# Expert phase: gather and scatter buffers, index columns and DMA semaphores go from two parities to four slots, with gathers issued a whole round ahead

A Trainium2 kernel in raw Bass, reviewed for correctness before it was run.

## The reference

~~~python
import math
import jax, jax.numpy as jnp
from jax import lax
import numpy as np
D_MODEL = 1024
BATCH = 1
SEQ = 512
DEPTH = 1
CHUNK = 64
N_META = 16
N_HEADS = 8
HEAD_DIM = 64
ATTN_WIDTH = N_HEADS * HEAD_DIM
Q_BLOCK = 128
POOL_WINDOWS = (2, 4, 8, 16)
POOL_GROUPS = len(POOL_WINDOWS)
POOL_WIDTH = D_MODEL // 2
POOL_GROUP_DIM = POOL_WIDTH // POOL_GROUPS
N_BRANCHES = 2
Q_OFF = 0
K_OFF = Q_OFF + ATTN_WIDTH
V_OFF = K_OFF + ATTN_WIDTH
F_OFF = V_OFF + ATTN_WIDTH
P_OFF = F_OFF + N_HEADS
G_OFF = P_OFF + POOL_WIDTH
IN_WIDTH = G_OFF + N_BRANCHES * D_MODEL
N_EXPERT_GROUPS = 4
EXPERTS_PER_GROUP = 8
EXPERT_HIDDEN = 256
TOP_K_EXPERTS = 2
RMS_EPS = 1e-6
kernel_name = "hybrid_fox_pool_hiermoe_block"
def rmsnorm(x, g):
    xf = x.astype(jnp.float32)
    y = xf * lax.rsqrt(jnp.mean(xf * xf, axis=-1, keepdims=True) + RMS_EPS)
    return (y * g.astype(jnp.float32)).astype(x.dtype)
def forgetting_attention(q, k, v, fcum):
    L = q.shape[2]
    n_blocks = -(-L // Q_BLOCK)
    pad = n_blocks * Q_BLOCK - L
    q = jnp.pad(q, ((0, 0), (0, 0), (0, pad), (0, 0)))
    k = jnp.pad(k, ((0, 0), (0, 0), (0, pad), (0, 0)))
    v = jnp.pad(v, ((0, 0), (0, 0), (0, pad), (0, 0)))
    fcum = jnp.pad(fcum, ((0, 0), (0, 0), (0, pad)))
    scale = 1.0 / math.sqrt(HEAD_DIM)
    outs = []
    for i in range(n_blocks):
        lo, hi = i * Q_BLOCK, (i + 1) * Q_BLOCK
        qb, kb, vb = q[:, :, lo:hi], k[:, :, :hi], v[:, :, :hi]
        s = jnp.einsum('bhqd,bhkd->bhqk', qb, kb).astype(jnp.float32) * scale
        s = s + (fcum[:, :, lo:hi, None] - fcum[:, :, None, :hi])
        mask = jnp.arange(hi)[None, :] <= (lo + jnp.arange(Q_BLOCK))[:, None]
        s = jnp.where(mask[None, None], s, -jnp.inf)
        p = jax.nn.softmax(s, axis=-1).astype(vb.dtype)
        outs.append(jnp.einsum('bhqk,bhkd->bhqd', p, vb))
    return jnp.concatenate(outs, axis=2)[:, :, :L]
def multiscale_pool(u, w_pool, pool_scale):
    B, L, C = u.shape
    ug = u.reshape(B, L, POOL_GROUPS, POOL_GROUP_DIM)
    cs = jnp.cumsum(ug.astype(jnp.float32), axis=1)
    cs = jnp.concatenate([jnp.zeros_like(cs[:, :1]), cs], axis=1)
    hi = jnp.arange(1, L + 1)
    windows = jnp.array(POOL_WINDOWS, dtype=jnp.int32)
    lo = jnp.maximum(hi[:, None] - windows[None, :], 0)
    grp = jnp.arange(POOL_GROUPS)[None, :]
    count = (hi[:, None] - lo).astype(jnp.float32)[None, :, :, None]
    mean = (cs[:, 1:] - cs[:, lo, grp]) / count
    mixed = (mean - ug.astype(jnp.float32)).astype(u.dtype)
    y = jnp.einsum('blgc,gcd->blgd', mixed, w_pool).reshape(B, L, C)
    return y * pool_scale
def hierarchical_moe(x2, w_group, b_group, w_router, b_router, w1, w3, w2):
    T = x2.shape[0]
    g_logits = (x2 @ w_group).astype(jnp.float32) + b_group.astype(jnp.float32)
    g_prob = jax.nn.softmax(g_logits, axis=-1)
    g_top, g_idx = lax.top_k(g_prob, 1)
    e_logits = ((x2 @ w_router).astype(jnp.float32) + b_router.astype(jnp.float32)
                ).reshape(T, N_EXPERT_GROUPS, EXPERTS_PER_GROUP)
    e_sel = jnp.take_along_axis(e_logits, g_idx[:, :, None], axis=1)[:, 0]
    e_prob = jax.nn.softmax(e_sel, axis=-1)
    e_top, e_idx = lax.top_k(e_prob, TOP_K_EXPERTS)
    e_w = e_top / jnp.sum(e_top, axis=-1, keepdims=True) * g_top
    w_within = jnp.sum(jax.nn.one_hot(e_idx, EXPERTS_PER_GROUP, dtype=jnp.float32)
                       * e_w[..., None], axis=1)
    combine = (jax.nn.one_hot(g_idx[:, 0], N_EXPERT_GROUPS, dtype=jnp.float32)[:, :, None]
               * w_within[:, None, :]).astype(x2.dtype)
    y = jnp.zeros_like(x2)
    for g in range(N_EXPERT_GROUPS):
        h1 = jnp.einsum('td,edf->tef', x2, w1[g])
        h3 = jnp.einsum('td,edf->tef', x2, w3[g])
        hh = jax.nn.silu(h1) * h3 * combine[:, g, :, None]
        y = y + jnp.einsum('tef,efd->td', hh, w2[g])
    return y
def setup_inputs(seed: int = 0) -> dict:
    key = jax.random.key(seed)
    ks = jax.random.split(key, 20)
    f32 = jnp.float32
    D, G, E, F = D_MODEL, N_EXPERT_GROUPS, EXPERTS_PER_GROUP, EXPERT_HIDDEN
    nrm = lambda k, shape, fan_in: jax.random.normal(k, shape, f32) * (fan_in ** -0.5)
    return {
        "x": jax.random.normal(ks[0], (BATCH, SEQ, D), f32),
        "meta_tokens": jax.random.normal(ks[1], (N_META, D), f32),
        "norm_mix_g": 1.0 + 0.05 * jax.random.normal(ks[2], (DEPTH, D), f32),
        "w_in": nrm(ks[3], (DEPTH, D, IN_WIDTH), D),
        "b_forget": jax.random.uniform(ks[4], (DEPTH, N_HEADS), f32, 3.0, 6.0),
        "q_norm_g": 1.0 + 0.05 * jax.random.normal(ks[5], (DEPTH, HEAD_DIM), f32),
        "k_norm_g": 1.0 + 0.05 * jax.random.normal(ks[6], (DEPTH, HEAD_DIM), f32),
        "w_up_attn": nrm(ks[7], (DEPTH, ATTN_WIDTH, D), ATTN_WIDTH),
        "w_pool": nrm(ks[8], (DEPTH, POOL_GROUPS, POOL_GROUP_DIM, POOL_GROUP_DIM), POOL_GROUP_DIM),
        "pool_scale": 1.0 + 0.1 * jax.random.normal(ks[9], (DEPTH, POOL_WIDTH), f32),
        "w_up_pool": nrm(ks[10], (DEPTH, POOL_WIDTH, D), POOL_WIDTH),
        "w_out": nrm(ks[11], (DEPTH, D, D), D),
        "norm_ffn_g": 1.0 + 0.05 * jax.random.normal(ks[12], (DEPTH, D), f32),
        "w_group": nrm(ks[13], (DEPTH, D, G), D),
        "b_group": 0.01 * jax.random.normal(ks[14], (DEPTH, G), f32),
        "w_router": nrm(ks[15], (DEPTH, D, G * E), D),
        "b_router": 0.01 * jax.random.normal(ks[16], (DEPTH, G * E), f32),
        "w1": nrm(ks[17], (DEPTH, G, E, D, F), D),
        "w3": nrm(ks[18], (DEPTH, G, E, D, F), D),
        "w2": nrm(ks[19], (DEPTH, G, E, F, D), F),
    }
def reference(x, meta_tokens, norm_mix_g, w_in, b_forget, q_norm_g, k_norm_g, w_up_attn,
              w_pool, pool_scale, w_up_pool, w_out, norm_ffn_g, w_group, b_group, w_router,
              b_router, w1, w3, w2):
    B = x.shape[0]
    meta = jnp.broadcast_to(meta_tokens.astype(x.dtype)[None], (B, N_META, D_MODEL))
    h = jnp.concatenate([meta, x], axis=1)
    L = h.shape[1]
    for l in range(DEPTH):
        hn = rmsnorm(h, norm_mix_g[l])
        proj = hn @ w_in[l]
        q = rmsnorm(proj[..., Q_OFF:K_OFF].reshape(B, L, N_HEADS, HEAD_DIM), q_norm_g[l])
        k = rmsnorm(proj[..., K_OFF:V_OFF].reshape(B, L, N_HEADS, HEAD_DIM), k_norm_g[l])
        v = proj[..., V_OFF:F_OFF].reshape(B, L, N_HEADS, HEAD_DIM)
        log_f = jax.nn.log_sigmoid(proj[..., F_OFF:P_OFF].astype(jnp.float32)
                                   + b_forget[l].astype(jnp.float32))
        fcum = jnp.cumsum(log_f, axis=1).transpose(0, 2, 1)
        o = forgetting_attention(q.transpose(0, 2, 1, 3), k.transpose(0, 2, 1, 3),
                                 v.transpose(0, 2, 1, 3), fcum)
        y_attn = o.transpose(0, 2, 1, 3).reshape(B, L, ATTN_WIDTH) @ w_up_attn[l]
        y_pool = multiscale_pool(proj[..., P_OFF:G_OFF], w_pool[l], pool_scale[l]) @ w_up_pool[l]
        gates = jax.nn.sigmoid(proj[..., G_OFF:].astype(jnp.float32)).astype(h.dtype)
        gates = gates.reshape(B, L, N_BRANCHES, D_MODEL)
        merged = gates[:, :, 0] * y_attn + gates[:, :, 1] * y_pool
        h = h + merged @ w_out[l]
        hn = rmsnorm(h, norm_ffn_g[l]).reshape(B * L, D_MODEL)
        y_ffn = hierarchical_moe(hn, w_group[l], b_group[l], w_router[l], b_router[l],
                                 w1[l], w3[l], w2[l])
        h = h + y_ffn.reshape(B, L, D_MODEL)
    return h[:, N_META:]
_drawn_inputs = setup_inputs
def setup_inputs(seed=0):
    import zlib
    import numpy as np
    out = dict(_drawn_inputs(seed))
    spreads = {}
    factors = {'q_norm_g': 3.275, 'k_norm_g': 3.395, 'b_group': 3.49, 'b_router': 4.338}
    for name, (base, spread) in spreads.items():
        noise = np.random.default_rng([zlib.crc32(name.encode()), seed]).standard_normal(out[name].shape)
        drawn = base * np.exp(spread * noise) if base else spread * noise
        out[name] = __import__('jax').numpy.asarray(drawn.astype(out[name].dtype))
    for name, factor in factors.items():
        out[name] = (out[name] * factor).astype(out[name].dtype)
    return out
~~~

## The kernel before

This version passed the check below.

Parts that the change does not touch are left out, as marked.

~~~python
import concourse.bass as bass
from concourse import mybir
F32 = mybir.dt.float32
F32R = mybir.dt.float32r
I32 = mybir.dt.int32
U32 = mybir.dt.uint32
ALU = mybir.AluOpType
ACT = mybir.ActivationFunctionType
AX = mybir.AxisListType
P = 128
D = 1024
KD = D // P
SEQ = 512
NT = SEQ // P
META = 16
L = META + SEQ
HEADS, DH = 8, 64
PAIRS = HEADS // 2
AW = HEADS * DH
NG, NE = 4, 8
EXPERTS = NG * NE
F = 256
CAP = 64
BLOCKS = SEQ // CAP
WINDOWS = (2, 4, 8, 16)
EPS = 1e-6
SKIP = 65536.0
Q_OFF, K_OFF, V_OFF = 0, AW, 2 * AW
F_OFF = 3 * AW
P_OFF = F_OFF + HEADS
G_OFF = P_OFF + AW
CHUNKS = (P_OFF, V_OFF, K_OFF, Q_OFF)
CP, CV, CK, CQ = range(4)
SLOTS = 4
ROUNDS = EXPERTS // SLOTS
C_ID, C_TRI, C_TRS, C_ONE, C_MASK, C_SLOT = (P * i for i in range(6))
C_I8 = 6 * P
C_VA = C_I8 + NE
C_VB = C_VA + 2 * NT
C_HALF = C_VB + 2 * NT
C_END = C_HALF + 1
NB = len(WINDOWS)
# ... lines 43 to 74 left out
def program(nc, x, meta_tokens, norm_mix_g, w_in, b_forget, q_norm_g, k_norm_g, w_up_attn, w_pool,
# ... lines 76 to 86 left out
    hn2_rows = nc.dram_tensor("hn2_rows", [2 * SEQ, D // 2], F32).ap()
    y_rows = nc.dram_tensor("y_rows", [4 * SEQ, D // 2], F32).ap()
    nf_rows = nc.dram_tensor("nf_rows", [HEADS, L], F32).ap()
    nf_pairs = nf_rows.rearrange("(q a) s -> q (a s)", a=2)
    BASE = 16512
    KB = 1024
# ... lines 93 to 151 left out
    QT = sb("QT", [P, SEQ], 31.5)
    KT = sb("KT", [P, L], 33.5)
# ... lines 154 to 188 left out
    top = route("top", [P, NT, 8])
    topi = route("topi", [P, NT, 8], U32)
    idf = route("idf", [P, NT, 2])
    gex = route("gex", [P, NT, NG])
# ... lines 193 to 199 left out
    chosen = route("chosen", [P, NT, EXPERTS])
    rank = route("rank", [P, 2 * NT])
    cmax = route("cmax", [P, 1])
    cmaxi = route("cmaxi", [P, 1], I32)
    skip = route("skip", [P, 2, EXPERTS])
    cand = route("cand", [P, NT * EXPERTS])
    idx = route("idx", [P, 2, EXPERTS], U32)
    gslot = route("gslot", [P, EXPERTS])
    pick = sb("pick", [P, 2 * NT, EXPERTS], 74)
    pickc = sb("pickc", [P, 2 * NT, EXPERTS], 75)
    vals = sb("vals", [P, 2 * NT, 3, EXPERTS], 76)
    rank1 = sb("rank1", [P, 2 * NT, P], 43)
    xg = [sb(f"xg{b}", [P, 512], 11 + 2 * b) for b in range(2)]
    xT = [sb(f"xT{b}", [P, 512], 15 + 2 * b) for b in range(2)]
    ye = [sb(f"ye{b}", [P, 512], 19 + 2 * b) for b in range(2)]
    hh = [sb(f"hh{b}", [P, P], 23 + b / 2) for b in range(2)]
    hhT = [sb(f"hhT{b}", [P, P], 24 + b / 2) for b in range(2)]
    ex = [sb(f"ex{b}", [P, P], 25 + b / 2) for b in range(2)]
    ixg = [sb(f"ixg{b}", [P, 1], 26 + b / 32, U32) for b in range(2)]
    ixs = [sb(f"ixs{b}", [P, 1], 26.125 + b / 32, U32) for b in range(2)]
    landed_flag = sb("landed_flag", [P, 1], 26.375)
    gcol = [sb(f"gcol{b}", [P, 1], 26.25 + b / 32) for b in range(2)]
    wslot_at = (82, 159.75, 183.75, 50)
    w13 = [sb(f"w13_{s}", [P, 2, 2, 4 * F], at) for s, at in enumerate(wslot_at)]
    w2s = [sb(f"w2s_{s}", [P, 2, D], at + 16) for s, at in enumerate(wslot_at)]
    yfin = sb("yfin", [P, 2, 2, D], 82)
    ps = [nc.alloc_psum_tensor(f"ps{b}", [P, 512], F32) for b in range(8)]
    def sem(name):
        return nc.alloc_semaphore(name)
    ld_x = [sem(f"ld_x{i}") for i in range(NT)]
    ld_first = sem("ld_first")
    ld_small = sem("ld_small")
# ... lines 232 to 245 left out
    chain_v, chain_c, chain_e, chain_t = (sem(f"chain_{n}") for n in "vcet")
    chain_a, chain_g = sem("chain_a"), sem("chain_g")
    sq_sum = sem("sq_sum")
    var_ok = sem("var_ok")
# ... lines 250 to 269 left out
    pt_done, pt_ev_a, pt_ev_v = sem("pt_done"), sem("pt_ev_a"), sem("pt_ev_v")
    pv_done, o_ev, ot_done, ot_ev = sem("pv_done"), sem("o_ev"), sem("ot_done"), sem("ot_ev")
    sta_hi, sta_lo = sem("sta_hi"), sem("sta_lo")
    g_done, g_exp, g_fin = sem("g_done"), sem("g_exp"), sem("g_fin")
    br_hi, br_lo = sem("br_hi"), sem("br_lo")
    up_done, up_read, mg_hi, mg_lo = sem("up_done"), sem("up_read"), sem("mg_hi"), sem("mg_lo")
    h2_ok = sem("h2_ok")
    hn2_ok, t2_done, t2_ev, lg_done = (sem(n) for n in ("hn2_ok", "t2_done", "t2_ev", "lg_done"))
    ge_in, ge_out, pe_in, pe_out = (sem(n) for n in ("ge_in", "ge_out", "pe_in", "pe_out"))
    ch_ok, cnt_done, cnt_ok = sem("ch_ok"), sem("cnt_done"), sem("cnt_ok")
    tab_in, tab_done, tab_ok = sem("tab_in"), sem("tab_done"), sem("tab_ok")
    xg_zero = sem("xg_zero")
    ga = [sem(f"ga{b}") for b in range(2)]
    sca = [sem(f"sca{b}") for b in range(2)]
    t_done, t_ev = sem("t_done"), sem("t_ev")
    up2_done, e2_done, hh_ok = sem("up2_done"), sem("e2_done"), sem("hh_ok")
    ht_done, ht_ev = sem("ht_done"), sem("ht_ev")
    dn_done, y_ev = sem("dn_done"), sem("y_ev")
    yf_ok = sem("yf_ok")
    passed = sem("passed")
    all_landed = sem("all_landed")
    def apart(eng):
        eng.sem_inc(passed, 1)
    def bc(ap, shape):
        return ap.to_broadcast(shape)
    N_SMALL = 11
    N_MOV_B = 4 * 4
    N_STA = 2 * KD + KD
    N_RT = NG + EXPERTS
    PAIR_STEPS = 1 + 3 * NT + 2 * NT
    EXPERT_STEPS = 4
    with nc.Block() as block:
        @block.sync
        def _(sp):
# ... lines 304 to 339 left out
            with sp.Fori(1, PAIRS) as p:
                for b in range(2):
                    sp.wait_ge(sta_lo, p * 4 + (2 * b - 2))
                    sp.dma_start(land_s[b][:, :, :],
                                 win[:, :, bass.ds(p * 512 + (G_OFF + 256 * b), 256)]).then_inc(ld_s[b], 16)
                sp.wait_ge(s_read, p * NT)
                sp.dma_start(nfb_flat, nf_pairs[bass.ds(p, 1), :].to_broadcast([P, 2 * L])).then_inc(ld_nfb, 16)
            for q in range(4):
                b = q % 2
# ... lines 349 to 359 left out
            def load_expert(e, s):
                sp.dma_start(w13[s][:, 0, :, :], w1e[bass.ds(e, 1)].rearrange("o p h f -> p (o h) f")).then_inc(ld_up[s], 16)
                sp.dma_start(w13[s][:, 1, :, :], w3e[bass.ds(e, 1)].rearrange("o p h f -> p (o h) f")).then_inc(ld_up[s], 16)
                sp.dma_start(w2s[s][:, :, :], w2e[bass.ds(e, 1)].rearrange("o p j d -> p (o j) d")).then_inc(ld_dn[s], 16)
            sp.wait_ge(up_done, KD)
            for s in range(3):
# ... lines 366 to 368 left out
            load_expert(3, 3)
            def load_round(r, e0):
                for s in range(SLOTS):
                    sp.wait_ge(dn_done, e0 + (s - SLOTS + 1))
                    load_expert(sp.snap(r * SLOTS + s, min_val=0, max_val=EXPERTS - 1), s)
            with sp.Fori(1, ROUNDS) as r:
                load_round(r, r * SLOTS)
            sp.wait_ge(cnt_ok, 1)
            fullest = sp.value_load(cmaxi[0:1, 0:1], min_val=0, max_val=SEQ)
            with sp.Fori(1, BLOCKS) as blk:
                with sp.If(fullest > blk * CAP):
                    with sp.Fori(0, ROUNDS) as r:
                        load_round(r, blk * EXPERTS + r * SLOTS)
            sp.wait_ge(all_landed, 1)
            for i in range(NT):
                b = i % 2
                if i >= 2:
                    sp.wait_ge(yf_ok, i - 1)
                for k in range(2):
                    r0 = 2 * (SEQ * k + P * i)
                    sp.dma_start(yfin[:, b, k, :],
                                 y_rows[r0:r0 + 2 * P, :].rearrange("(p h) d -> p (h d)", h=2)).then_inc(ld_y[b], 16)
            for i in range(NT):
                sp.wait_ge(yf_ok, i + 1)
                sp.dma_start(out_rows[i], h2[:, i, :]).then_inc(st_out, 16)
            sp.wait_ge(st_out, 16 * NT)
        @block.gpsimd
        def _(pool):
            last_row, last_result = pool.to_reg(2 * SEQ - 1), pool.to_reg(4 * SEQ - 1)
            def gather(e, col, b, n, count, t_wait):
                if count is not None:
                    pool.wait_ge(ga[b], count)
                    pool.wait_ge(t_done, t_wait)
                    apart(pool)
                pool.tensor_copy(ixg[b][:, :], idx[:, 0, bass.ds(col, 1)]).then_inc(chain_g, 1)
                pool.wait_ge(chain_g, n)
                apart(pool)
                pool.indirect_dma_start(
                    out=xg[b][:, :], out_offset=None, in_=hn2_rows,
                    in_offset=bass.IndirectOffsetOnAxis(ap=ixg[b][:, 0:1], axis=0),
                    bounds_check=last_row, oob_is_err=False).then_inc(ga[b], 16)
            def scatter(e, col, b, n, count):
                pool.wait_ge(y_ev, e + 1)
                if count is not None:
                    pool.wait_ge(sca[b], count)
                apart(pool)
                pool.tensor_copy(ixs[b][:, :], idx[:, 1, bass.ds(col, 1)]).then_inc(chain_g, 1)
                pool.wait_ge(chain_g, n)
                apart(pool)
                pool.indirect_dma_start(
                    out=y_rows, out_offset=bass.IndirectOffsetOnAxis(ap=ixs[b][:, 0:1], axis=0),
                    in_=ye[b][:, :], in_offset=None,
                    bounds_check=last_result, oob_is_err=False).then_inc(sca[b], 16)
            def round_(r, e0, first=False, last=False):
                for s in range(SLOTS):
                    b = s % 2
                    if not (last and s == SLOTS - 1):
                        gather(e0 + (s + 1), r * SLOTS + (s + 1), 1 - b, e0 * 2 + (2 * s + 2),
                               None if first and s == 0 else e0 * 8 + 16 * ((s + 1) // 2), e0 + s)
                    end = last and s == SLOTS - 1
                    scatter(e0 + s, r * SLOTS + s, b, e0 * 2 + (2 * s + 3 - end),
                            None if first and s < 2 else e0 * 8 + 16 * (s // 2))
            pool.wait_ge(tab_ok, 1)
            pool.wait_ge(xg_zero, 1)
            for b in range(2):
                pool.wait_ge(st_hn2[b], 16 * (NT // 2))
            gather(0, 0, 0, 1, None, None)
            round_(0, 0, first=True)
            with pool.Fori(1, ROUNDS - 1) as r:
                round_(r, r * SLOTS)
            round_(ROUNDS - 1, (ROUNDS - 1) * SLOTS, last=True)
            for b in range(2):
                pool.wait_ge(sca[b], 16 * EXPERTS // 2)
            pool.wait_ge(cnt_ok, 1)
            fullest = pool.value_load(cmaxi[0:1, 0:1], min_val=0, max_val=SEQ)
            with pool.Fori(1, BLOCKS) as blk:
                with pool.If(fullest > blk * CAP):
                    e0 = blk * EXPERTS
                    pool.wait_ge(tab_ok, blk + 1)
                    gather(e0, 0, 0, e0 * 2 + 1, e0 * 8, e0)
                    with pool.Fori(0, ROUNDS - 1) as r:
                        round_(r, blk * EXPERTS + r * SLOTS)
                    round_(ROUNDS - 1, e0 + (ROUNDS - 1) * SLOTS, last=True)
                    for b in range(2):
                        pool.wait_ge(sca[b], e0 * 8 + 8 * EXPERTS)
            pool.memset(landed_flag[:, :], 0.0).then_inc(all_landed, 1)
        @block.scalar
        def _(act):
            link = Chain(act, chain_a)
            def estimate(dst, src, tmp):
                link(act.activation(tmp, src, ACT.Ln))
                act.activation(dst, tmp, ACT.Exp, scale=-0.5).then_inc(rs_est, 1)
            act.wait_ge(ld_first, 48)
            act.wait_ge(var_ok, 1)
            link(act.activation(junk[0:META, :], meta_in[:, :], ACT.Square, accum_out=ss[0:META, NT:NT + 1]))
            for i in range(NT):
                act.wait_ge(ld_x[i], 16)
# ... lines 466 to 471 left out
            act.wait_ge(ld_small, 16 * N_SMALL)
            act.activation(wf_hi[:, :, :], wf[:, :, :], ACT.Copy).then_inc(wf_h, 1)
            for n in range(2 * NT):
                i, half = n // 2, n % 2
                act.wait_ge(tp_done, n + 1)
                act.activation(hnT[0][:, 4 * half:4 * half + 4, META + P * i:META + P * (i + 1)],
                               ps[n % 4][:, :].rearrange("p (k t) -> p k t", k=4), ACT.Copy).then_inc(hi_ok, 1)
            act.wait_ge(tp_done, 2 * NT + 1)
            act.activation(hnT[0][:, :, 0:META], ps[4][:, 0:KD * META].rearrange("p (k t) -> p k t", k=KD),
                           ACT.Copy).then_inc(hi_ok, 1)
            def move_hi(n, src):
                if n >= 2:
                    c, kp = divmod(n - 2, 4)
                    if kp < 3:
                        act.wait_ge(mov_used, 3 * c + kp + 1)
                    else:
                        act.wait_ge(acc_done, NT * (c + 1))
                act.activation(mov[n % 2][0][:, :, :], src, ACT.Copy).then_inc(mov_hi, 1)
            def evacuate(c):
                for i in (0, 2):
                    act.wait_ge(acc_done, NT * c + i + 1)
                    act.activation(raw[:, c, i, :], ps[i][:, :], ACT.Copy).then_inc(acc_ev_a, 1)
            for c in range(4):
                act.wait_ge(ld_b[c], 16)
                for kp in range(4):
                    move_hi(4 * c + kp, land_b[c][:, 2 * kp:2 * kp + 2, :])
                    if kp == 0 and c > 0:
                        evacuate(c - 1)
                if c == 2:
# ... lines 501 to 505 left out
            for j in range(3):
                last = act.activation(rawm[:, j, :], ps[6][32 * j:32 * j + META, :], ACT.Copy)
            last.then_inc(meta_ev, 1)
            act.wait_ge(acc_ev_v, 8)
# ... lines 510 to 518 left out
            act.wait_ge(ld_s[0], 16)
            act.activation(sta[0][0][:, :, :], land_s[0][:, :, 0:P], ACT.Copy).then_inc(sta_hi, 1)
            def exps(n, i):
                w = META + P * (i + 1)
# ... lines 523 to 527 left out
            with act.Fori(0, PAIRS) as p:
                act.wait_ge(qk_t, p + 1)
                act.activation(QT[:, :], ps[7][:, :], ACT.Copy, scale=gain_q[:, 0:1]).then_inc(q_ev, 1)
                exps(p * NT + 1, 0)
                for i in range(NT):
                    act.wait_ge(pt_done, p * NT + (i + 1))
                    act.activation(pT[:, 0, 0:P * (i + 1)], ps[1][:, 0:P * (i + 1)], ACT.Copy)
                    act.activation(pTm[:, :, :].rearrange("p a t -> p (a t)"), ps[6][0:META, 0:2 * P],
                                   ACT.Copy).then_inc(pt_ev_a, 1)
                    if i < NT - 1:
                        exps(p * NT + (i + 2), i + 1)
                    b, s = (i + 1) % 2, (i + 1) // 2 % 2
                    if b == 0:
                        act.wait_ge(ld_s[s], p * 16 + (32 if i == NT - 1 else 16))
                    act.activation(sta[b][0][:, :, :], land_s[s][:, :, P * b:P * (b + 1)], ACT.Copy).then_inc(sta_hi, 1)
                    act.wait_ge(g_done, p * NT + (i + 1))
                    act.activation(gates[:, bass.ds(p * NT + i, 1), :].rearrange("p o t -> p (o t)"), ps[0][:, :],
                                   ACT.Exp, scale=-1.0).then_inc(g_exp, 1)
            act.wait_ge(ot_ev, PAIRS)
            act.activation(brT[0][:, 0:4, :], oT[:, :, :], ACT.Copy)
            act.activation(brT[0][:, 4:8, :], poolT[:, :, :], ACT.Copy).then_inc(br_hi, 1)
            for c in range(KD):
                n = 2 * KD + c + 1
                b, s = n % 2, n // 2 % 2
                if n < N_STA:
                    if b == 0:
                        act.wait_ge(ld_s[s], 16 * (PAIRS + 1 + (n - 2 * KD) // 4))
                    if c >= 1:
                        act.wait_ge(up_done, c)
                    act.activation(sta[b][0][:, :, :], land_s[s][:, :, P * b:P * (b + 1)], ACT.Copy).then_inc(sta_hi, 1)
                act.wait_ge(up_read, c + 1)
                act.activation(mgT[0][:, c, :], mg[c % 2][:, :], ACT.Copy).then_inc(mg_hi, 1)
            act.wait_ge(up_done, KD)
            for c in range(2):
# ... lines 562 to 572 left out
            for n in range(2 * NT):
                i = n // 2
                if n % 2 == 0:
                    act.wait_ge(hn2_ok, i + 1)
                    act.dma_start(hn2_rows[2 * P * i:2 * P * (i + 1), :].rearrange("(p h) d -> p (h d)", h=2),
                                  hn2[:, i % 2, :]).then_inc(st_hn2[i % 2], 16)
                act.wait_ge(t2_done, n + 1)
                if i >= 2:
                    act.wait_ge(lg_done, i - 1)
                act.activation(hn2T[:, i % 2, 4 * (n % 2):4 * (n % 2) + 4, :].rearrange("p k t -> p (k t)"),
                               ps[n % 4][:, :], ACT.Copy).then_inc(t2_ev, 1)
            act.wait_ge(ge_in, 1)
            act.activation(gex[:, :, :], gex[:, :, :], ACT.Exp).then_inc(ge_out, 1)
            act.wait_ge(pe_in, 1)
            act.activation(p2[:, :], p2[:, :], ACT.Exp).then_inc(pe_out, 1)
            def x_ev(e, b):
                act.wait_ge(t_done, e + 1)
                act.activation(xT[b][:, :], ps[b][:, :], ACT.Copy).then_inc(t_ev, 1)
            def round_(e0, first=False, last=False):
                for s in range(SLOTS):
                    b = s % 2
                    act.wait_ge(up2_done, e0 + (s + 1))
                    act.activation(ex[b][:, :], ps[2 + b][:, 0:P], ACT.Exp, scale=-1.0).then_inc(e2_done, 1)
                    if not (last and s == SLOTS - 1):
                        x_ev(e0 + (s + 1), 1 - b)
                    act.wait_ge(dn_done, e0 + (s + 1))
                    if not (first and s < 2):
                        act.wait_ge(sca[b], e0 * 8 + 16 * (s // 2))
                    act.activation(ye[b][:, :], ps[6 + b][:, :], ACT.Copy).then_inc(y_ev, 1)
            x_ev(0, 0)
            round_(0, first=True)
            with act.Fori(1, ROUNDS - 1) as r:
                round_(r * SLOTS)
            round_(SLOTS * (ROUNDS - 1), last=True)
            act.wait_ge(cnt_ok, 1)
            fullest = act.value_load(cmaxi[0:1, 0:1], min_val=0, max_val=SEQ)
            with act.Fori(1, BLOCKS) as blk:
                with act.If(fullest > blk * CAP):
                    x_ev(blk * EXPERTS, 0)
                    with act.Fori(0, ROUNDS - 1) as r:
                        round_(blk * EXPERTS + r * SLOTS)
                    round_(blk * EXPERTS + SLOTS * (ROUNDS - 1), last=True)
        @block.vector
        def _(dve):
# ... lines 617 to 636 left out
            for n in range(2 * NT):
                i, half = n // 2, n % 2
                at = (slice(None), slice(4 * half, 4 * half + 4), slice(META + P * i, META + P * (i + 1)))
                dve.wait_ge(hi_ok, n + 1)
                tt(hnT[1][at], ps[n % 4][:, :].rearrange("p (k t) -> p k t", k=4), hnT[0][at].bitcast(F32),
# ... lines 642 to 653 left out
            for c in range(4):
                for kp in range(4):
                    move_lo(4 * c + kp, land_b[c][:, 2 * kp:2 * kp + 2, :])
                    if kp == 0 and c > 0:
                        evacuate(c - 1)
                if c == 1:
# ... lines 660 to 672 left out
            ts(nfT[:, META:L], ps[7][0:HEADS, :], -1.0, None, ALU.mult)
            ts(nfT[:, 0:META], ps[4][0:HEADS, 0:META], -1.0, None, ALU.mult).then_inc(fc_ev, 1)
            ts(gain_q[:, :], gain_q[:, :], DH ** -0.5, None, ALU.mult)
            for g in range(NB):
# ... lines 677 to 680 left out
            by_head = sq[:, :, :].rearrange("p i (h d) -> p (i h) d", d=DH)
            dve.reduce_sum(ssh[:, 1, 0:NT, :].rearrange("p i h -> p (i h)"), by_head, axis=AX.X).then_inc(var_ok, 1)
            dve.wait_ge(sq_sum, 3)
            link(dve.reduce_sum(ssh[:, 0, 0:NT, :].rearrange("p i h -> p (i h)"), by_head, axis=AX.X))
            ts(nh1[:, :, :, :], ssh[:, :, :, :], 1.0 / DH, EPS, ALU.mult, ALU.add).then_inc(var_ok, 1)
            for g in range(NB):
                dve.wait_ge(pool_done, g + 1)
                ts(poolT[:, g, :], ps[g][:, :], scale_pool[:, g:g + 1], None, ALU.mult).then_inc(pool_ev, 1)
            dve.wait_ge(rs_est, 2)
            refine(rsh[:, :, :, :], nh1[:, :, :, :], nh2[:, :, :, :])
# ... lines 691 to 693 left out
            def scores(p, n, i):
# ... lines 695 to 705 left out
                pair(dve.reduce_max(mx[:, :], sc[:, :, 0:META + w], axis=AX.X))
                ts(nmx[:, :], mx[:, :], -1.0, None, ALU.mult).then_inc(s_read, 1)
            with dve.Fori(0, PAIRS) as p:
                pair.settle(p * PAIR_STEPS)
# ... lines 710 to 719 left out
                ts(KT[:, META:L], ps[5][:, :], gain_k[:, 0:1], None, ALU.mult)
                ts(KT[:, 0:META], ps[4][:, 0:META], gain_k[:, 0:1], None, ALU.mult).then_inc(k_ev, 1)
                dve.wait_ge(sm_done, p + 1)
                dve.tensor_copy(smeta[:, 0, :, :].rearrange("p i s -> p (i s)"), ps[4][:, 0:NT * META])
# ... lines 724 to 744 left out
                dve.wait_ge(ot_done, p * NT + NT)
                dve.tensor_copy(oT[:, bass.ds(p, 1), :].rearrange("p o t -> p (o t)"), ps[7][:, :]).then_inc(ot_ev, 1)
                assert pair.k == PAIR_STEPS, pair.k
            dve.wait_ge(br_hi, 1)
# ... lines 749 to 803 left out
            link(tt(cand[:, :].rearrange("p (i g e) -> p i g e", i=NT, g=NG),
                    lg[:, :, NG:].rearrange("p i (g e) -> p i g e", g=NG),
                    bc(ohg[:, :, :].unsqueeze(3), [P, NT, NG, NE]), ALU.mult))
            link(dve.reduce_sum(esel[:, :, :], cand[:, :].rearrange("p (i g e) -> p i e g", i=NT, g=NG), axis=AX.X))
            top8(esel)
            tt(p2[:, :], top[:, :, 1], top[:, :, 0], ALU.subtract).then_inc(pe_in, 1)
# ... lines 810 to 819 left out
            dve.wait_ge(ge_out, 1)
            link(dve.reduce_sum(gtop[:, :], gex[:, :, :], axis=AX.X))
            dve.wait_ge(pe_out, 1)
            link(ts(r2[:, :], p2[:, :], 1.0, None, ALU.add))
            link(tt(r2[:, :], r2[:, :], gtop[:, :], ALU.mult))
            link(dve.reciprocal(gate2[:, :, 0], r2[:, :]))
# ... lines 826 to 830 left out
            dve.wait_ge(cnt_done, 1)
            link(dve.reduce_max(cmax[:, :], ps[6][:, 0:EXPERTS], axis=AX.X))
            before = ps[5][:, 0:NT * EXPERTS].rearrange("p (i e) -> p i e", i=NT)
            pci = pickc[:, :, :].rearrange("p (i k) e -> p i k e", k=2)
            for k in range(2):
                last = tt(pci[:, :, k, :], pki[:, :, k, :], before, ALU.mult)
            link(last)
            dve.tensor_copy(cmaxi[:, :], cmax[:, :]).then_inc(cnt_ok, 1)
            link(dve.reduce_sum(rank[:, :], pickc[:, :, :], axis=AX.X))
            for b in range(2):
                dve.wait_ge(st_hn2[b], 16 * (NT // 2))
            dve.wait_ge(t2_done, 2 * NT)
            for b in range(2):
                last = dve.memset(xg[b][:, :], 0.0)
            last.then_inc(xg_zero, 1)
            def make_tables(n, step):
                tt(rank1[:, :, :], bc(cst[:, C_SLOT:C_SLOT + P].unsqueeze(1), [P, 2 * NT, P]),
                   bc(rank[:, :].unsqueeze(2), [P, 2 * NT, P]), ALU.is_equal).then_inc(tab_in, 1)
                dve.wait_ge(tab_done, n)
                tab = ps[7][:, 0:2 * EXPERTS]
                flat = skip[:, :, :].rearrange("p v e -> p (v e)")
                step(ts(flat, tab, 0.0, SKIP, ALU.is_equal, ALU.mult))
                dve.tensor_copy(gslot[:, :], ps[7][:, 2 * EXPERTS:3 * EXPERTS])
                stt(idx[:, :, :].rearrange("p v e -> p (v e)"), tab, cst[:, C_HALF:C_HALF + 1], flat,
                    ALU.add, ALU.add).then_inc(tab_ok, 1)
            make_tables(1, link)
            dve.wait_ge(tab_ok, 1)
            turn = Chain(dve, chain_e)
            def round_(r, e0):
                turn.settle(e0 * EXPERT_STEPS)
                for s in range(SLOTS):
                    b = s % 2
                    turn(dve.tensor_copy(gcol[b][:, :], gslot[:, bass.ds(r * SLOTS + s, 1)]))
                    dve.wait_ge(e2_done, e0 + (s + 1))
                    turn(ts(ex[b][:, :], ex[b][:, :], 1.0, None, ALU.add))
                    turn(dve.reciprocal(ex[b][:, :], ex[b][:, :]))
                    turn(stt(hh[b][:, :], ps[2 + b][:, 0:P], gcol[b][:, 0:1], ex[b][:, :], ALU.mult, ALU.mult))
                    tt(hh[b][:, :], hh[b][:, :], ps[2 + b][:, P:2 * P], ALU.mult).then_inc(hh_ok, 1)
                    dve.wait_ge(ht_done, e0 + (s + 1))
                    dve.tensor_copy(hhT[b][:, :], ps[4 + b][:, 0:P]).then_inc(ht_ev, 1)
                assert turn.k == EXPERT_STEPS * SLOTS
            with dve.Fori(0, ROUNDS) as r:
                round_(r, r * SLOTS)
            fullest = dve.value_load(cmaxi[0:1, 0:1], min_val=0, max_val=SEQ)
            fill = Chain(dve, chain_t)
            with dve.Fori(1, BLOCKS) as blk:
                with dve.If(fullest > blk * CAP):
                    fill.settle(blk * 2 - 2)
                    fill(ts(rank[:, :], rank[:, :], float(-CAP), None, ALU.add))
                    for b in range(2):
                        dve.wait_ge(sca[b], blk * (8 * EXPERTS))
                    make_tables(blk + 1, fill)
                    dve.wait_ge(tab_ok, blk + 1)
                    apart(dve)
                    with dve.Fori(0, ROUNDS) as r:
                        round_(r, blk * EXPERTS + r * SLOTS)
            for i in range(NT):
                b = i % 2
                dve.wait_ge(ld_y[b], 32 * (i // 2 + 1))
                link(tt(h2[:, i, :], h2[:, i, :], yfin[:, b, 0, :], ALU.add))
                tt(h2[:, i, :], h2[:, i, :], yfin[:, b, 1, :], ALU.add).then_inc(yf_ok, 1)
        @block.tensor
        def _(pe):
            mm, tp = pe.matmul, pe.transpose
            def split_mm(dst, held, moved, first, final):
                for n, (u, v) in enumerate(((0, 0), (0, 1), (1, 0))):
                    last = mm(dst, held[u], moved[v], start=first and n == 0, stop=final and n == 2)
                return last
            pe.wait_ge(ld_first, 48)
# ... lines 900 to 922 left out
            last.then_inc(f_done, 1)
            def accumulate(n0, held, before=None):
                for kp in range(4):
                    pe.wait_ge(mov_lo, n0 + (kp + 1))
                    for k2 in range(2):
                        k = 2 * kp + k2
                        for i in range(NT):
                            if k == 0 and before is not None:
                                before(i)
                            last = split_mm(ps[i][:, :], [h[:, k, held[1] + P * i:held[1] + P * (i + 1)] for h in held[0]],
# ... lines 933 to 989 left out
            with pe.Fori(0, PAIRS) as p:
# ... lines 991 to 1004 left out
                for i in range(NT):
# ... lines 1006 to 1026 left out
                    for a in range(2):
                        dst = ps[6][:, 2 * P + DH * a:2 * P + DH * (a + 1)]
                        cols = bass.ds(p * P + DH * a, DH)
                        for j in range(i + 1):
                            mm(dst, pT[:, a, P * j:P * (j + 1)], raw[:, CV, j, cols], start=j == 0, stop=False)
                        last = mm(dst, pTm[:, a, :], rawm[:, CV, cols], start=False, stop=True)
                    last.then_inc(pv_done, 1)
                    pe.wait_ge(o_ev, p * NT + (i + 1))
                    tp(ps[7][:, P * i:P * (i + 1)], oN[:, :], ident).then_inc(ot_done, 1)
            pe.wait_ge(br_lo, 1)
            def up(c0, first):
                for b in range(2):
                    pe.wait_ge(sta_lo, c0 + (2 * KD + b + 1))
                    if not first:
                        pe.wait_ge(up_read, c0 + (b - 1))
                    for br in range(2):
# ... lines 1043 to 1047 left out
            with pe.Fori(1, KD // 2) as q:
                up(q * 2, False)
            pe.wait_ge(mg_lo, KD)
            accumulate(N_MOV_B, (mgT, 0))
# ... lines 1052 to 1072 left out
            for i in range(NT):
                dst = ps[5][:, EXPERTS * i:EXPERTS * (i + 1)]
                for j in range(i):
                    mm(dst, ones, chosen[:, j, :], start=j == 0, stop=False)
                mm(dst, tri_strict, chosen[:, i, :], start=i == 0, stop=True)
            for i in range(NT):
                last = mm(ps[6][:, 0:EXPERTS], ones, chosen[:, i, :], start=i == 0, stop=i == NT - 1)
            last.then_inc(cnt_done, 1)
            def table():
                for ik in range(2 * NT):
                    last = mm(ps[7][:, 0:3 * EXPERTS], rank1[:, ik, :],
                              vals[:, ik, :, :].rearrange("p v e -> p (v e)"), start=ik == 0, stop=ik == 2 * NT - 1)
                last.then_inc(tab_done, 1)
            pe.wait_ge(tab_in, 1)
            table()
            def turn_rows(e0, s, b, gathers):
                pe.wait_ge(ga[b], gathers)
                xr = xg[b][:, :].rearrange("p (q c) -> p c q", c=4)
                for c in range(4):
                    last = tp(ps[b][:, P * c:P * (c + 1)], xr[:, c, :], ident)
                last.then_inc(t_done, 1)
            def round_(r16, e0, first=False, last_round=False):
                for s in range(SLOTS):
                    b = s % 2
                    pe.wait_ge(t_ev, e0 + (s + 1))
                    pe.wait_ge(ld_up[s], r16 * 2 + 32)
                    for c in range(4):
                        for h in range(2):
                            held = xT[b][:, P * c + CAP * h:P * c + CAP * (h + 1)]
                            for fh in range(2):
                                k = F * c + P * fh
                                last = mm(ps[2 + b][CAP * fh:CAP * (fh + 1), 0:2 * P].rearrange("p (w f) -> p w f", w=2),
                                          held, w13[s][:, :, h, k:k + P],
                                          start=c == 0 and h == 0, stop=c == 3 and h == 1)
                    last.then_inc(up2_done, 1)
                    if not (last_round and s == SLOTS - 1):
                        turn_rows(e0, s + 1, 1 - b, e0 * 8 + 16 * ((s + 1) // 2 + 1))
                    pe.wait_ge(hh_ok, e0 + (s + 1))
                    tp(ps[4 + b][:, 0:P], hh[b][:, :], ident).then_inc(ht_done, 1)
                    pe.wait_ge(ht_ev, e0 + (s + 1))
                    pe.wait_ge(ld_dn[s], r16 + 16)
                    if not (first and s < 2):
                        pe.wait_ge(y_ev, e0 + (s - 1))
                    for j in range(2):
                        for dh in range(2):
                            last = mm(ps[6 + b][CAP * dh:CAP * (dh + 1), :], hhT[b][:, CAP * j:CAP * (j + 1)],
                                      w2s[s][:, j, 512 * dh:512 * (dh + 1)], start=j == 0, stop=j == 1)
                    last.then_inc(dn_done, 1)
            turn_rows(0, 0, 0, 16)
            round_(0, 0, first=True)
            with pe.Fori(1, ROUNDS - 1) as r:
                round_(r * 16, r * SLOTS)
            round_(16 * (ROUNDS - 1), SLOTS * (ROUNDS - 1), last_round=True)
            pe.wait_ge(cnt_ok, 1)
            fullest = pe.value_load(cmaxi[0:1, 0:1], min_val=0, max_val=SEQ)
            with pe.Fori(1, BLOCKS) as blk:
                with pe.If(fullest > blk * CAP):
                    pe.wait_ge(tab_in, blk + 1)
                    pe.wait_ge(y_ev, blk * EXPERTS)
                    table()
                    turn_rows(blk * EXPERTS, 0, 0, blk * (8 * EXPERTS) + 16)
                    with pe.Fori(0, ROUNDS - 1) as r:
                        round_(blk * (16 * ROUNDS) + r * 16, blk * EXPERTS + r * SLOTS)
                    round_(blk * (16 * ROUNDS) + 16 * (ROUNDS - 1), blk * EXPERTS + SLOTS * (ROUNDS - 1), last_round=True)
_INS = ["x", "meta_tokens", "norm_mix_g", "w_in", "b_forget", "q_norm_g", "k_norm_g", "w_up_attn", "w_pool",
        "pool_scale", "w_up_pool", "w_out", "norm_ffn_g", "w_group", "b_group", "w_router", "b_router", "w1", "w3", "w2"]
def kernel(**inputs):
    import numpy as np
    import concourse.bacc as bacc
    from concourse.bass_utils import run_bass_kernel_spmd
    nc = bacc.Bacc("TRN2", target_bir_lowering=False, num_devices=1)
    arrays, args = {}, []
    given = {name: np.ascontiguousarray(inputs[name]) for name in _INS}
    given.update(constants())
    for name, a in given.items():
        arrays[f"in_{name}"] = a
        args.append(nc.dram_tensor(f"in_{name}", a.shape, mybir.dt.from_np(a.dtype), kind="ExternalInput").ap())
    args.append(nc.dram_tensor("out_0", (1, SEQ, D), F32, kind="ExternalOutput").ap())
# ... lines 1151 to 1154 left out
~~~

## The change

The expert phase used two alternating buffers for gathered rows and two for results, so the Pool engine could start a gather only one expert ahead. This version gives each of the four weight slots its own `xg`, `ye`, `ixg`, `ixs`, `ga` and `sca`. Four gathers are issued before the first round, and each round then issues the gathers of the next one. The aim is to hide indirect-DMA latency behind the matmuls and give each scatter a full round to land before its result buffer is reused.

~~~diff
--- before.py
+++ after.py
@@ -208,16 +208,16 @@
     pick = sb("pick", [P, 2 * NT, EXPERTS], 74)
     pickc = sb("pickc", [P, 2 * NT, EXPERTS], 75)
     vals = sb("vals", [P, 2 * NT, 3, EXPERTS], 76)
     rank1 = sb("rank1", [P, 2 * NT, P], 43)
-    xg = [sb(f"xg{b}", [P, 512], 11 + 2 * b) for b in range(2)]
-    xT = [sb(f"xT{b}", [P, 512], 15 + 2 * b) for b in range(2)]
-    ye = [sb(f"ye{b}", [P, 512], 19 + 2 * b) for b in range(2)]
+    xg = [sb(f"xg{s}", [P, 512], 11 + 2 * s) for s in range(SLOTS)]
+    xT = [sb(f"xT{b}", [P, 512], 19 + 2 * b) for b in range(2)]
+    ye = [sb(f"ye{s}", [P, 512], 106.5 + 2 * s) for s in range(SLOTS)]
     hh = [sb(f"hh{b}", [P, P], 23 + b / 2) for b in range(2)]
     hhT = [sb(f"hhT{b}", [P, P], 24 + b / 2) for b in range(2)]
     ex = [sb(f"ex{b}", [P, P], 25 + b / 2) for b in range(2)]
-    ixg = [sb(f"ixg{b}", [P, 1], 26 + b / 32, U32) for b in range(2)]
-    ixs = [sb(f"ixs{b}", [P, 1], 26.125 + b / 32, U32) for b in range(2)]
+    ixg = [sb(f"ixg{s}", [P, 1], 26 + s / 32, U32) for s in range(SLOTS)]
+    ixs = [sb(f"ixs{s}", [P, 1], 26.125 + s / 32, U32) for s in range(SLOTS)]
     landed_flag = sb("landed_flag", [P, 1], 26.375)
     gcol = [sb(f"gcol{b}", [P, 1], 26.25 + b / 32) for b in range(2)]
     wslot_at = (82, 159.75, 183.75, 50)
     w13 = [sb(f"w13_{s}", [P, 2, 2, 4 * F], at) for s, at in enumerate(wslot_at)]
@@ -278,10 +278,10 @@
     ge_in, ge_out, pe_in, pe_out = (sem(n) for n in ("ge_in", "ge_out", "pe_in", "pe_out"))
     ch_ok, cnt_done, cnt_ok = sem("ch_ok"), sem("cnt_done"), sem("cnt_ok")
     tab_in, tab_done, tab_ok = sem("tab_in"), sem("tab_done"), sem("tab_ok")
     xg_zero = sem("xg_zero")
-    ga = [sem(f"ga{b}") for b in range(2)]
-    sca = [sem(f"sca{b}") for b in range(2)]
+    ga = [sem(f"ga{s}") for s in range(SLOTS)]
+    sca = [sem(f"sca{s}") for s in range(SLOTS)]
     t_done, t_ev = sem("t_done"), sem("t_ev")
     up2_done, e2_done, hh_ok = sem("up2_done"), sem("e2_done"), sem("hh_ok")
     ht_done, ht_ev = sem("ht_done"), sem("ht_ev")
     dn_done, y_ev = sem("dn_done"), sem("y_ev")
@@ -394,64 +394,63 @@
             sp.wait_ge(st_out, 16 * NT)
         @block.gpsimd
         def _(pool):
             last_row, last_result = pool.to_reg(2 * SEQ - 1), pool.to_reg(4 * SEQ - 1)
-            def gather(e, col, b, n, count, t_wait):
-                if count is not None:
-                    pool.wait_ge(ga[b], count)
-                    pool.wait_ge(t_done, t_wait)
+            def gather(col, s, n, gathers=None, turned=None):
+                if gathers is not None:
+                    pool.wait_ge(ga[s], gathers)
+                    pool.wait_ge(t_done, turned)
                     apart(pool)
-                pool.tensor_copy(ixg[b][:, :], idx[:, 0, bass.ds(col, 1)]).then_inc(chain_g, 1)
+                pool.tensor_copy(ixg[s][:, :], idx[:, 0, bass.ds(col, 1)]).then_inc(chain_g, 1)
                 pool.wait_ge(chain_g, n)
                 apart(pool)
                 pool.indirect_dma_start(
-                    out=xg[b][:, :], out_offset=None, in_=hn2_rows,
-                    in_offset=bass.IndirectOffsetOnAxis(ap=ixg[b][:, 0:1], axis=0),
-                    bounds_check=last_row, oob_is_err=False).then_inc(ga[b], 16)
-            def scatter(e, col, b, n, count):
+                    out=xg[s][:, :], out_offset=None, in_=hn2_rows,
+                    in_offset=bass.IndirectOffsetOnAxis(ap=ixg[s][:, 0:1], axis=0),
+                    bounds_check=last_row, oob_is_err=False).then_inc(ga[s], 16)
+            def scatter(e, col, s, n, scatters=None):
                 pool.wait_ge(y_ev, e + 1)
-                if count is not None:
-                    pool.wait_ge(sca[b], count)
+                if scatters is not None:
+                    pool.wait_ge(sca[s], scatters)
                 apart(pool)
-                pool.tensor_copy(ixs[b][:, :], idx[:, 1, bass.ds(col, 1)]).then_inc(chain_g, 1)
+                pool.tensor_copy(ixs[s][:, :], idx[:, 1, bass.ds(col, 1)]).then_inc(chain_g, 1)
                 pool.wait_ge(chain_g, n)
                 apart(pool)
                 pool.indirect_dma_start(
-                    out=y_rows, out_offset=bass.IndirectOffsetOnAxis(ap=ixs[b][:, 0:1], axis=0),
-                    in_=ye[b][:, :], in_offset=None,
-                    bounds_check=last_result, oob_is_err=False).then_inc(sca[b], 16)
+                    out=y_rows, out_offset=bass.IndirectOffsetOnAxis(ap=ixs[s][:, 0:1], axis=0),
+                    in_=ye[s][:, :], in_offset=None,
+                    bounds_check=last_result, oob_is_err=False).then_inc(sca[s], 16)
             def round_(r, e0, first=False, last=False):
                 for s in range(SLOTS):
-                    b = s % 2
-                    if not (last and s == SLOTS - 1):
-                        gather(e0 + (s + 1), r * SLOTS + (s + 1), 1 - b, e0 * 2 + (2 * s + 2),
-                               None if first and s == 0 else e0 * 8 + 16 * ((s + 1) // 2), e0 + s)
-                    end = last and s == SLOTS - 1
-                    scatter(e0 + s, r * SLOTS + s, b, e0 * 2 + (2 * s + 3 - end),
-                            None if first and s < 2 else e0 * 8 + 16 * (s // 2))
+                    if not last:
+                        gather(r * SLOTS + (SLOTS + s), s, e0 * 2 + (SLOTS + 2 * s + 1), e0 * 4 + 16, e0 + (s + 1))
+                    scatter(e0 + s, r * SLOTS + s, s, e0 * 2 + (SLOTS + (s + 1 if last else 2 * s + 2)),
+                            None if first else e0 * 4)
             pool.wait_ge(tab_ok, 1)
             pool.wait_ge(xg_zero, 1)
             for b in range(2):
                 pool.wait_ge(st_hn2[b], 16 * (NT // 2))
-            gather(0, 0, 0, 1, None, None)
+            for s in range(SLOTS):
+                gather(s, s, s + 1)
             round_(0, 0, first=True)
             with pool.Fori(1, ROUNDS - 1) as r:
                 round_(r, r * SLOTS)
             round_(ROUNDS - 1, (ROUNDS - 1) * SLOTS, last=True)
-            for b in range(2):
-                pool.wait_ge(sca[b], 16 * EXPERTS // 2)
+            for s in range(SLOTS):
+                pool.wait_ge(sca[s], 16 * ROUNDS)
             pool.wait_ge(cnt_ok, 1)
             fullest = pool.value_load(cmaxi[0:1, 0:1], min_val=0, max_val=SEQ)
             with pool.Fori(1, BLOCKS) as blk:
                 with pool.If(fullest > blk * CAP):
                     e0 = blk * EXPERTS
                     pool.wait_ge(tab_ok, blk + 1)
-                    gather(e0, 0, 0, e0 * 2 + 1, e0 * 8, e0)
+                    for s in range(SLOTS):
+                        gather(s, s, e0 * 2 + (s + 1), e0 * 4, e0)
                     with pool.Fori(0, ROUNDS - 1) as r:
                         round_(r, blk * EXPERTS + r * SLOTS)
                     round_(ROUNDS - 1, e0 + (ROUNDS - 1) * SLOTS, last=True)
-                    for b in range(2):
-                        pool.wait_ge(sca[b], e0 * 8 + 8 * EXPERTS)
+                    for s in range(SLOTS):
+                        pool.wait_ge(sca[s], e0 * 4 + 16 * ROUNDS)
             pool.memset(landed_flag[:, :], 0.0).then_inc(all_landed, 1)
         @block.scalar
         def _(act):
             link = Chain(act, chain_a)
@@ -595,11 +594,11 @@
                     act.activation(ex[b][:, :], ps[2 + b][:, 0:P], ACT.Exp, scale=-1.0).then_inc(e2_done, 1)
                     if not (last and s == SLOTS - 1):
                         x_ev(e0 + (s + 1), 1 - b)
                     act.wait_ge(dn_done, e0 + (s + 1))
-                    if not (first and s < 2):
-                        act.wait_ge(sca[b], e0 * 8 + 16 * (s // 2))
-                    act.activation(ye[b][:, :], ps[6 + b][:, :], ACT.Copy).then_inc(y_ev, 1)
+                    if not first:
+                        act.wait_ge(sca[s], e0 * 4)
+                    act.activation(ye[s][:, :], ps[6 + b][:, :], ACT.Copy).then_inc(y_ev, 1)
             x_ev(0, 0)
             round_(0, first=True)
             with act.Fori(1, ROUNDS - 1) as r:
                 round_(r * SLOTS)
@@ -839,10 +838,10 @@
             link(dve.reduce_sum(rank[:, :], pickc[:, :, :], axis=AX.X))
             for b in range(2):
                 dve.wait_ge(st_hn2[b], 16 * (NT // 2))
             dve.wait_ge(t2_done, 2 * NT)
-            for b in range(2):
-                last = dve.memset(xg[b][:, :], 0.0)
+            for s in range(SLOTS):
+                last = dve.memset(xg[s][:, :], 0.0)
             last.then_inc(xg_zero, 1)
             def make_tables(n, step):
                 tt(rank1[:, :, :], bc(cst[:, C_SLOT:C_SLOT + P].unsqueeze(1), [P, 2 * NT, P]),
                    bc(rank[:, :].unsqueeze(2), [P, 2 * NT, P]), ALU.is_equal).then_inc(tab_in, 1)
@@ -876,10 +875,10 @@
             with dve.Fori(1, BLOCKS) as blk:
                 with dve.If(fullest > blk * CAP):
                     fill.settle(blk * 2 - 2)
                     fill(ts(rank[:, :], rank[:, :], float(-CAP), None, ALU.add))
-                    for b in range(2):
-                        dve.wait_ge(sca[b], blk * (8 * EXPERTS))
+                    for s in range(SLOTS):
+                        dve.wait_ge(sca[s], blk * (16 * ROUNDS))
                     make_tables(blk + 1, fill)
                     dve.wait_ge(tab_ok, blk + 1)
                     apart(dve)
                     with dve.Fori(0, ROUNDS) as r:
@@ -1084,11 +1083,11 @@
                               vals[:, ik, :, :].rearrange("p v e -> p (v e)"), start=ik == 0, stop=ik == 2 * NT - 1)
                 last.then_inc(tab_done, 1)
             pe.wait_ge(tab_in, 1)
             table()
-            def turn_rows(e0, s, b, gathers):
-                pe.wait_ge(ga[b], gathers)
-                xr = xg[b][:, :].rearrange("p (q c) -> p c q", c=4)
+            def turn_rows(s, b, gathers):
+                pe.wait_ge(ga[s], gathers)
+                xr = xg[s][:, :].rearrange("p (q c) -> p c q", c=4)
                 for c in range(4):
                     last = tp(ps[b][:, P * c:P * (c + 1)], xr[:, c, :], ident)
                 last.then_inc(t_done, 1)
             def round_(r16, e0, first=False, last_round=False):
@@ -1105,9 +1104,9 @@
                                           held, w13[s][:, :, h, k:k + P],
                                           start=c == 0 and h == 0, stop=c == 3 and h == 1)
                     last.then_inc(up2_done, 1)
                     if not (last_round and s == SLOTS - 1):
-                        turn_rows(e0, s + 1, 1 - b, e0 * 8 + 16 * ((s + 1) // 2 + 1))
+                        turn_rows((s + 1) % SLOTS, 1 - b, e0 * 4 + (16 if s < SLOTS - 1 else 32))
                     pe.wait_ge(hh_ok, e0 + (s + 1))
                     tp(ps[4 + b][:, 0:P], hh[b][:, :], ident).then_inc(ht_done, 1)
                     pe.wait_ge(ht_ev, e0 + (s + 1))
                     pe.wait_ge(ld_dn[s], r16 + 16)
@@ -1117,9 +1116,9 @@
                         for dh in range(2):
                             last = mm(ps[6 + b][CAP * dh:CAP * (dh + 1), :], hhT[b][:, CAP * j:CAP * (j + 1)],
                                       w2s[s][:, j, 512 * dh:512 * (dh + 1)], start=j == 0, stop=j == 1)
                     last.then_inc(dn_done, 1)
-            turn_rows(0, 0, 0, 16)
+            turn_rows(0, 0, 16)
             round_(0, 0, first=True)
             with pe.Fori(1, ROUNDS - 1) as r:
                 round_(r * 16, r * SLOTS)
             round_(16 * (ROUNDS - 1), SLOTS * (ROUNDS - 1), last_round=True)
@@ -1129,9 +1128,9 @@
                 with pe.If(fullest > blk * CAP):
                     pe.wait_ge(tab_in, blk + 1)
                     pe.wait_ge(y_ev, blk * EXPERTS)
                     table()
-                    turn_rows(blk * EXPERTS, 0, 0, blk * (8 * EXPERTS) + 16)
+                    turn_rows(0, 0, blk * (16 * ROUNDS) + 16)
                     with pe.Fori(0, ROUNDS - 1) as r:
                         round_(blk * (16 * ROUNDS) + r * 16, blk * EXPERTS + r * SLOTS)
                     round_(blk * (16 * ROUNDS) + 16 * (ROUNDS - 1), blk * EXPERTS + SLOTS * (ROUNDS - 1), last_round=True)
 _INS = ["x", "meta_tokens", "norm_mix_g", "w_in", "b_forget", "q_norm_g", "k_norm_g", "w_up_attn", "w_pool",
~~~

## The check

The check is the build for the chip, then a run in the instruction-level simulator with its race detector on. The run must end, and the outputs must be finite and agree with the reference within bounds. The ways it can end:

A. it passes
B. a data race: two accesses to the same memory (SBUF, PSUM or DRAM) that nothing orders, a PSUM bank conflict among them
C. a semaphore race: a wait that different increments can meet, or an increment or clear that is not ordered with a wait and can change what the wait sees
D. deadlock or hang: instructions wait on each other for ever, whether the build finds the cycle, the simulator stops, or the run times out
E. NaN or inf turns up in an output or on the way
F. wrong values: finite, but they differ from the reference by more than the check allows
G. a read of memory that was never written or still holds another tile's data, or an access out of bounds
H. the build refuses the kernel: no space, an operand or instruction that the hardware rules do not allow, or a check of the builder such as low-precision accumulation
I. the chip stops the program with an error

## The review, before the run

**Pool's copy counter.** Four prologue gathers bring `chain_g` to 4. A full round adds eight, in the order gather, scatter per slot.
- In round r, slot s, the gather waits `e0 * 2 + (SLOTS + 2 * s + 1)`. That is 8r+5+2s, and the scatter's value is one more. Round 0 gives 5, 6, …, 12.
- The last round starts from 60 and waits 61 to 64.
- Block 1 starts at `e0 * 2 + (s + 1)`, which is 65. All match.

**`ga[s]` and `xg[s]`.**
- Before round r's prefetch, slot s has had r+1 gathers. The wait `e0 * 4 + 16` equals 16(r+1).
- Pool also waits `t_done` for `e0 + (s + 1)`, the transposes that read this `xg[s]`. PE does one `turn_rows` before the rounds and four per round, less one in the last, so 32 per block. The block prologue's `turned=e0` fits.
- PE waits `e0 * 4 + 16` for slots 1 to 3 and `+ 32` for slot 0 of the next round. The last round gives 28·4+16 = 128, exactly eight gathers. Block entry, `blk * (16 * ROUNDS) + 16`, also fits.
- A slot never has two gathers in flight on one semaphore.

**`sca[s]`, `ye[s]`, `ixs[s]`.**
- ACT waits `sca[s]` for `e0 * 4` = 16r before writing `ye[s]`, and Pool waits for the same value before rewriting `ixs[s]`. Round 0 correctly omits both waits.
- A later increment cannot meet the wait early, because the next scatter needs ACT's next `y_ev`.
- DVE waits all four for 128·blk before rebuilding `idx`. Pool waits for all four before `all_landed`.

**Deadlock.** Step s of Pool needs the transposes of e0+s, which PE made one step earlier. Its scatter then needs `y_ev`. PE reaches that point using gathers issued in the previous round, or this round's slot-0 gather for the step-3 turn. No cycle was found. Overflow blocks are skipped monotonically, so their counts stay consistent.

**Ordering lost with the old waits.** A gather used to imply that the result of the expert two before it had been evacuated. The remaining hazards have their own waits:
- `ps[6 + b]` is held by `y_ev` at `e0 + (s - 1)`.
- `ps[2 + b]` and `ex` are held by `hh_ok`.
- `hh`, `hhT` and `ps[4 + b]` are held by `ht_done` and `ht_ev`.
- `ps[b]` and `xT[b]` are held by `t_done`, `t_ev` and PE order.

Scatters to `y_rows` already overlapped pairwise before the change. They write separate rows.

**Layout.**
- `xg` fills 11–19 KB, `xT` 19–23, and `hh` still starts at 23.
- The index columns step by 32 bytes: `ixg` 26.0–26.094, `ixs` 26.125–26.219. `gcol` starts at 26.25. None overlap.
- `ye` fills 106.5–114.5. It clears weight slot 0, whose `w2s` ends at 106, and slot 1 at 159.75.

**Earlier use of those bytes.** DVE now zeroes 15–19 KB sooner than ACT used to write `xT` there. It has by then waited `st_hn2`, `t2_done`, `cnt_done` and both exps. Anything needed for the rest of the phase would already have been clobbered by the old `xT`. `xT` at 19–23 is first written after `t_done`, which lies behind the router and the tables.

**Least trust.** This goes to `ye` at 106.5 KB, because the tenants of that range are in omitted lines. Earlier accesses by PE and DVE precede `dn_done`, so a dead tenant that only they touched is safely ordered. A live one such as `h2` would be clobbered. The visible addresses (11, 19, then `rank1` at 43) suggest a 16 KB `h2` at 27–43. That would leave 106.5 to projection buffers that are finished.

**Other checks.** All four `xg` are zeroed before a partial gather can leave rows untouched. `ye` is written in full from PSUM. The largest prefetched column is 6·4+7 = 31, inside `idx`. Four more semaphores are a small demand against the 256 on the core, of which some are reserved. The arithmetic is unchanged.

Chances: A 80%, B 5%, C 2%, D 3%, E 1%, F 5%, G 2%, H 2%, I 0%.

Forecast: A.

## The result

The version passed the check.

## Why

No earlier failing try is shown, so the account rests on the passing run and on the printed lines.

**Prefetch into `xg[s]`.** Before round r's gather, slot s has received r+1 gathers, and `e0 * 4 + 16` with `e0 = 4r` is 16(r+1). Pool also waits `t_done` for `e0 + (s + 1)`, the transposes of the expert now held in `xg[s]`. At slot 0 of a block's first round, a wait of `e0 + s` would let the DMA write while PE still reads that slot. At the other steps the preceding scatter's `y_ev` wait already lies behind those transposes, because PE turns the next expert before its `dn_done`.

**Slot 0 read across the round boundary.** At s = 3 PE turns the next round's slot 0, through `(s + 1) % SLOTS` and the value `(16 if s < SLOTS - 1 else 32)`. `ga[0]` has already reached 16r+16 for the present round, so a plain `+ 16` would be met at once. PE could then read `xg[0]` while the new gather was in flight, giving a race or old rows. Round 6 waits 24·4+32 = 128, exactly eight gathers, so the block entry `blk * (16 * ROUNDS) + 16` continues the count.

**Reuse of `ye[s]` and `ixs[s]`.** Slot s has had r scatters before round r. ACT waits `act.wait_ge(sca[s], e0 * 4)`, which is 16r, and Pool waits for the same value before its copy into `ixs[s]`. Round 0 of the first block needs neither. The old factor of eight belonged to two semaphores with sixteen experts each per block. Kept here, it would ask for 32r where only 16r can have arrived, and the engines would stop.

**Pool's own order.** `chain_g` starts each block's rounds at 64·blk+4. It rises by eight in a full round and by four in the last, so a block ends at 64·(blk+1). The next block's prologue waits for that value plus one to four. The index copy is therefore finished before each indirect DMA reads it.

**Rebuilding `idx`.** DVE waits on all four `sca[s]` for `blk * (16 * ROUNDS)`. Every earlier index copy precedes the last scatters in Pool's order.

**Layout.** `xg` ends at 19 KB where `xT` now begins, and `xT` ends at 23 where `hh` begins. Leaving `xT` at 15 would have put it on `xg[2]`. `ye` covers 106.5–114.5, and slot 0's `w2s` ends at 106. The index columns end before `gcol` at 26.25.

**What the evidence does not settle.** The earlier tenants of 106.5–114.5 KB and 11–23 KB are in omitted lines. The pass says they did no detected harm, but the ordering cannot be quoted. The overflow blocks run only if `fullest > blk * CAP`, and nothing printed shows that the checked inputs reached that. Their counts follow from the code alone. No timing is shown, so the gain from the earlier gathers is not run.

## On a chip

The code now allows more indirect DMAs from the Pool queue in flight together, and no chip run is shown. The Trainium skill's page "DMA: Bandwidth & Descriptors" advises one semaphore per in-flight slot, which the new `ga[s]` and `sca[s]` follow. Descriptor-ring pressure and real timing are left open by a simulator pass.

## The review in hindsight

The forecast was right. The step that decided it was counting `ga[s]`, `sca[s]` and `chain_g` separately through round 0, the last round and block entry. The `+ 32` wait for the next round's slot 0 was part of that count.

It also listed hazards that the old order of gathers behind scatters could have covered by side effect, and named the waits that hold each, together with PE order for `ps[b]` and `xT[b]`.

One statement went further than its support. "They write separate rows", said of the scatters, has no line behind it, because parts of the tables that set the row indices are omitted. Up to four scatters may now be outstanding, so that claim carries more weight than before. The run agrees with it but the review did not show it.

The doubt about `ye` at 106.5 KB was fair: its earlier tenants cannot be read from the printed lines.

## What to carry to other kernels

When buffers go from two to four, recount each wait per slot: the increments each split semaphore receives per trip change, so old factors can become unreachable or too weak. Look hardest at the wait that crosses a round boundary, where the slot index wraps and its target must rise by one more completion. The skill's DMA page gives the reason for one semaphore per in-flight slot: a shared count can be met by another transfer's early completions. Follow every moved buffer to its new neighbours and to the earlier users of its bytes.
